# A change to a kernel

A Trainium2 kernel in Tile for eight cores. Each change is traced through the code before it is run; then its result is given, and at the end why.

## The inputs

From the reference program:

~~~python
D_MODEL = 1024
BATCH = 1
SEQ = 1024
DEPTH = 1
MIX_WIDTH = D_MODEL
GDN_WIDTH = MIX_WIDTH // 2
GDN_HEAD_DIM = 64
GDN_HEADS = GDN_WIDTH // GDN_HEAD_DIM
GDN_CHUNK = 64
CONV_K = 5
SGU_WIDTH = MIX_WIDTH - GDN_WIDTH
SGU_GROUPS = 4
SGU_GROUP_DIM = SGU_WIDTH // SGU_GROUPS
SGU_CHUNK = 128
FF_DIM = 4 * D_MODEL
EPS = 1e-6
SPLIT_SIZES = (GDN_WIDTH, GDN_WIDTH, GDN_WIDTH, GDN_WIDTH,
               GDN_HEADS, GDN_HEADS, GDN_HEADS, GDN_HEADS,
               SGU_WIDTH, SGU_WIDTH)
SPLIT_POINTS = tuple(int(s) for s in np.cumsum(SPLIT_SIZES)[:-1])
IN_COLS = sum(SPLIT_SIZES)
kernel_name = "hybrid_gdn_sgu_encoder_block"
_first_inputs = setup_float32
_narrow_inputs = setup_float32
~~~

The reference program's inputs, by name, type and shape, before any split over the cores:

~~~text
x: bfloat16 [1, 1024, 1024]
norm_mix: bfloat16 [1, 1024]
w_in: bfloat16 [1, 1024, 3104]
conv_w: bfloat16 [1, 5, 1536]
a_log_fwd: bfloat16 [1, 8]
dt_bias_fwd: bfloat16 [1, 8]
a_log_bwd: bfloat16 [1, 8]
dt_bias_bwd: bfloat16 [1, 8]
gdn_norm: bfloat16 [1, 64]
sgu_v_norm: bfloat16 [1, 4, 128]
sgu_w: bfloat16 [1, 4, 128, 128]
sgu_b: bfloat16 [1, 4, 128]
sgu_out_norm: bfloat16 [1, 4, 128]
w_out: bfloat16 [1, 1024, 1024]
norm_ffn: bfloat16 [1, 1024]
w_ff1: bfloat16 [1, 1024, 4096]
w_ff2: bfloat16 [1, 4096, 1024]
norm_final: bfloat16 [1024]
~~~

## The kernel

This version passes the check below. Parts that the changes do not touch are left out, as marked.

~~~python
from contextlib import ExitStack
import numpy as np
import ml_dtypes
from concourse import bass, mybir
AF = mybir.ActivationFunctionType
ALU = mybir.AluOpType
AX = mybir.AxisListType
BF = mybir.dt.bfloat16
F32 = mybir.dt.float32
EPS = 1e-6
LEVELS = (1, 2, 4, 8, 16, 32)
def input_shard_spec():
# ... lines 13 to 19 left out
def _consts():
    i = np.arange(128)
    same = (i[:, None] // 64) == (i[None, :] // 64)
# ... lines 23 to 26 left out
    c = np.arange(64)[None, :]
    parts = {
# ... lines 29 to 32 left out
        "ones_bd": same,
        "uc0": pm <= c,
        "uc1": pm >= c,
        "mb0": np.where(c >= pm, 0.0, -1000.0),
        "mb1": np.where(c <= pm, 0.0, -1000.0),
        "i64": pm == c,
    }
    for b in LEVELS:
        for d in range(2):
            cc = np.array([x for x in range(64) if (x // b) % 2 == d])[None, :]
            parts["nm%d_%d" % (b, d)] = -1.0 * ((pm // (2 * b) == cc // (2 * b)) & ((pm // b) % 2 == 1 - d))
    off, cols, at = {}, [], 0
    for k, v in parts.items():
        v = np.asarray(v, dtype=np.float32)
        off[k] = (at, v.shape[1])
        cols.append(v)
        at += v.shape[1]
    early = [eq, i[:, None] == (i[None, :] + 64) % 128, (i[:, None] // 64) == np.arange(2)[None, :]]
    early = np.concatenate([np.asarray(v, dtype=np.float32) for v in early], axis=1)
    return np.concatenate(cols, axis=1).astype(ml_dtypes.bfloat16), off, early.astype(ml_dtypes.bfloat16)
def kernel(tc, ins, outs):
    nc = tc.nc
    carr, coff, iarr = _consts()
    cdram = nc.inline_tensor(carr, name="kconsts")
    idram = nc.inline_tensor(iarr, name="kident")
    x = ins["x"][0]
    w_in = ins["w_in"][0].rearrange("(k p) c -> p k c", p=128)
    ET = mybir.EngineType
    with ExitStack() as es:
        pool = es.enter_context(tc.sbuf_pool(name="sb", bufs=1))
        pp = es.enter_context(tc.psum_pool(name="ps", bufs=8))
# ... lines 64 to 74 stand in the diff
            return wpool.tile(shape, BF, name=name, tag="w")
        V, A, G, T = nc.vector, nc.scalar, nc.gpsimd, nc.tensor
        mm = T.matmul
        wg = S("wg", [128, 8, 256])
        wgate_all = S("wgate_all", [128, 8, 32])
        xT_ = [W("xT%d" % h, [128, 4, 1024]) for h in range(2)]
        def xT(k):
            return xT_[k // 4][:, k % 4, :]
        cst = S("cst", [128, carr.shape[1]])
        ident_t = S("ident", [128, 258])
        ident, swap, oneblk = ident_t[:, 0:128], ident_t[:, 128:256], ident_t[:, 256:258]
        nmr = S("nmr", [8, 128])
        rows = S("rows", [16, 128])
# ... lines 88 to 90 left out
        vg_bc = S("vg_bc", [128, 512])
        nfin_bc = S("nfin_bc", [128, 1024])
        xo = S("xo", [128, 1024])
        sgw = S("sgw", [128, 4, 128])
        w_sv = W("w_sv", [128, 8, 512])
        w_su = W("w_su", [128, 8, 512])
        w_out = [W("wout%d" % h, [128, 4, 1024]) for h in range(2)]
        w1 = [W("w1_%d" % f, [128, 8, 512]) for f in range(8)]
        def C(key):
            a, n = coff[key]
            return cst[:, a:a + n]
# ... lines 102 to 115 stand in the diff
        cw = ins["conv_w"][0]
        G.dma_start(out=cwr[:], in_=cw.rearrange("t (j c) -> t j c", j=3)[:, :, bass.ds(pid_g * 64, 64)])
        G.dma_start(out=wgate_all[:], in_=w_in[:, :, 2048:2080])
# ... lines 119 to 125 stand in the diff
        nc.sync.dma_start(out=rows[8:12, :], in_=ins["sgu_out_norm"][0])
        nc.sync.dma_start(out=rows[12:16, :], in_=ins["sgu_b"][0])
        nc.sync.dma_start(out=sgw[:], in_=ins["sgu_w"][0].rearrange("g t s -> t g s"))
        nc.sync.dma_start(out=gdn_bc[:], in_=ins["gdn_norm"][0:1, :].to_broadcast([128, 64]))
        nc.sync.dma_start(out=vg_bc[:], in_=ins["sgu_v_norm"][0:1].rearrange("a g c -> a (g c)").to_broadcast([128, 512]))
        for h in range(2):
            nc.sync.dma_start(out=w_out[h][:], in_=ins["w_out"][0].rearrange("(k p) c -> p k c", p=128)[:, 4 * h:4 * h + 4, :])
        for f in range(8):
            nc.sync.dma_start(out=w1[f][:], in_=ins["w_ff1"][0].rearrange("(k p) c -> p k c", p=128)[:, :, f * 512:(f + 1) * 512])
            if f == 3:
                nc.sync.dma_start(out=nfin_bc[:], in_=ins["norm_final"][:].unsqueeze(0).to_broadcast([128, 1024]))
        def bc8(ap, n=64):
            return ap.unsqueeze(1).to_broadcast([128, 8, n])
        def sc64(ap):
            return ap.unsqueeze(2).to_broadcast([128, 8, 64])
        epsb = S("epsb", [128, 1], F32)
        ones1 = S("ones1", [128, 1])
        onesm = S("onesm", [128, 128])
        V.memset(epsb[:], EPS)
        V.memset(ones1[:], 1.0)
        V.memset(onesm[:], 1.0)
        def warm(ps, n):
            for _ in range(n):
                mm(ps[:], lhsT=zz[:, 0:128], rhs=zz[:], start=True, stop=True)
        wps = PS([128, 512], name="warm")
        warm(wps, 6)
        nps = PS([128, 8], name="nps")
        nT = S("nT", [128, 8], F32)
        mm(nps[:], lhsT=nmr[:], rhs=ident[0:8, 0:8], start=True, stop=True)
        V.tensor_copy(nT[:], nps[:])
        warm(wps, 5)
        wgs = S("wgs", [128, 8, 256])
# ... lines 158 to 160 left out
        G.tensor_copy(wgate[:], wgate_all[:].rearrange("p k (g h) -> p k g h", h=8)[:, :, :, bass.ds(pid_g, 1)].rearrange("p k g h -> p k (g h)"))
        V.memset(sgn[:, 0:2], -1.0)
        V.memset(sgn[:, 2:4], 1.0)
        Q_, K_, V_, Z_ = range(4)
        ss_b = PS([128, 8], name="ss")
        gt_b = PS([128, 8, 4], name="gt")
        pj = [PS([128, 512], name="pj%d" % j) for j in range(4)]
        rT = S("rT", [128, 16], F32)
        cwT = S("cwT", [128, 3, 5], F32)
        cdiag = S("cdiag", [128, 3, 5, 128])
        xdiag = S("xdiag", [128, 3, 5, 128])
        xoT = S("xoT", [128, 8, 128])
        swT = S("swT", [128, 4, 128])
        xss = S("xss", [128, 1], F32)
        xr = S("xr", [128, 1], F32)
        ea = S("ea", [128, 2], F32)
        junk = S("junk", [128, 1024])
        mm(ss_b[:], lhsT=zz[:, 0:128], rhs=zz[:, 0:8], start=True, stop=False)
        mm(gt_b[:].rearrange("p a b -> p (a b)"), lhsT=zz[:, 0:128], rhs=zz[:, 0:32], start=True, stop=False)
        def gates(k):
            for t in range(8):
                mm(gt_b[:, t, :], lhsT=xT(k)[:, t * 128:(t + 1) * 128], rhs=wgate2[:, k, :], start=False, stop=False, skip_group_check=True)
        for k in range(8):
# ... lines 184 to 194 stand in the diff
                    for r in (0, 64):
                        mm(cps[r:r + 64, j, :], lhsT=cwr[:, j, :], rhs=ident[0:5, 0:5], start=True, stop=True)
                V.tensor_scalar(cwT[:], cps[:], 0.5, None, op0=ALU.mult)
                V.tensor_mul(wgate2[:], wgate[:], sgn[:].unsqueeze(1).to_broadcast([128, 8, 4]))
                V.tensor_mul(wgate2[:], wgate2[:], nT[:].unsqueeze(2).to_broadcast([128, 8, 4]))
            if k >= 3:
                gates(k - 3)
        for j in (K_, V_, Q_):
            for t in range(5):
# ... lines 204 to 210 stand in the diff
        mm(gt_b[:].rearrange("p a b -> p (a b)"), lhsT=zz[:, 0:128], rhs=zz[:, 0:32], start=False, stop=True)
        lnx = S("lnx", [128, 8], F32)
        rstd = S("rstd", [128, 8], F32)
        rstb = S("rstb", [128, 8])
        A.activation(ea[:], par[:, 0:2], AF.Exp)
        A.activation(lnx[:], ss_b[:], AF.Ln, bias=epsb[:], scale=1.0 / 1024)
        A.activation(rstb[:], lnx[:], AF.Exp, scale=-0.5)
        A.activation(rstd[:], lnx[:], AF.Exp, scale=-0.5)
        rb = S("rb", [128, 512])
        rbp = PS([128, 512], name="rbp")
        for t in range(4):
# ... lines 222 to 229 stand in the diff
        V.tensor_add(gy[:, :, 2:4], gy[:, :, 2:4], par[:, 2:4].unsqueeze(1).to_broadcast([128, 8, 2]))
        A.activation(ga[:], gy[:], AF.Abs)
        A.activation(ga[:], ga[:], AF.Exp, scale=-1.0)
        A.activation(ga[:], ga[:], AF.Ln, bias=1.0)
        A.preload_act_table_set("exp_and_others")
        xp = S("xp", [128, 4, 516])
        G.memset(xp[:, :, 0:2], 0.0)
        G.memset(xp[:, :, 514:516], 0.0)
        def xpm(j):
            V.tensor_mul(xp[:, j, 2:514], pj[j][:], rb[:])
        xpm(K_)
        sp = S("sp", [128, 8, 4], F32)
        V.scalar_tensor_tensor(sp[:], gy[:], 0.0, ga[:], op0=ALU.max, op1=ALU.add)
        gf = S("gf", [128, 4, 8], F32)
        ghi = S("ghi", [128, 4, 8])
        glo = S("glo", [128, 4, 8])
        for d in range(2):
            V.tensor_scalar(gf[:, d, :], sp[:, :, 2 + d], ea[:, d:d + 1], -1.0, op0=ALU.mult, op1=ALU.mult)
        V.tensor_scalar(gf[:, 2:4, :], sp[:, :, 0:2].rearrange("p t d -> p d t"), -1.0, None, op0=ALU.mult)
# ... lines 249 to 259 stand in the diff
            cp = PS([128, 512], name="cp%d" % j)
            for t in range(5):
                mm(cp[:], lhsT=cdiag[:, j, t, :], rhs=xp[:, j, t:t + 512], start=(t == 0), stop=(t == 4))
            for (t, n) in ((4, 2), (3, 1)):
                mm(cp[0:64, 512 - n:512], lhsT=xdiag[:, j, t, 0:64], rhs=xp[:, j, 2:2 + n], start=False, stop=True, skip_group_check=True)
            for (t, n) in ((0, 2), (1, 1)):
                mm(cp[64:128, 0:n], lhsT=xdiag[:, j, t, 64:128], rhs=xp[:, j, 514 - n:514], start=False, stop=True, skip_group_check=True)
            return cp
        def tanh(j, cp):
# ... lines 269 to 288 stand in the diff
            for t in range(4):
                mm(ssn[j][:, t, :], lhsT=sq[:, j, t * 128:(t + 1) * 128], rhs=oneblk, start=True, stop=True)
        def ss8(j):
            return ssn[j][:].rearrange("p t h -> p h t")
        def v8(ap):
            return ap.rearrange("p (h t) -> p h t", h=2)
        def gram(src):
            dst = [PS([128, 4, 64], name="gram") for _ in range(2)]
            for t in range(4):
                for (h, r) in ((0, 0), (1, 64), (0, 64), (1, 0)):
# ... lines 299 to 324 stand in the diff
        MT = S("MT", [128, 2, 8, 64])
        for d in range(2):
# ... lines 327 to 334 stand in the diff
            for n, j in enumerate((a, b)):
                for t in range(4):
                    T.transpose(tp[:, n, t, :], act[:, j, t * 128:(t + 1) * 128], ident)
            return tp
        def untok(eng, tp, n, j):
            src = tp[:, n].rearrange("p t (h c) -> p t h c", h=2)
            dst = tok[:, j].rearrange("p (h t) c -> p t h c", h=2)
            (eng.tensor_copy if eng is V else eng.copy)(dst, src)
        quads = [(p, r) for p in range(8) for r in (0, 64)]
        Xs = [S("xs%d" % d, [128, 8, 64]) for d in range(2)]
        Ts = [S("ts%d" % d, [128, 8, 64]) for d in range(2)]
        E = {}
        for d in range(2):
            G.tensor_copy(Xs[d][:], bc8(i64))
            G.tensor_copy(Ts[d][:], bc8(i64))
        for b in LEVELS:
# ... lines 351 to 390 stand in the diff
        kg = [S("kg%d" % d, [128, 8, 64]) for d in range(2)]
        kd = [S("kd%d" % d, [128, 8, 64]) for d in range(2)]
        dq = [S("dq%d" % d, [128, 8, 64]) for d in range(2)]
# ... lines 394 to 408 stand in the diff
                G.tensor_mul(dq[d][:], bc8(i64), sc64(ecum[:, d, 0, :]))
            G.tensor_mul(sq[:, Q_], act[:, Q_], act[:, Q_])
            G.tensor_mul(zg[:], z_tok, bc8(gdn_bc[:]))
        def half(ap, b, which):
            return ap.rearrange("p (g two b) -> p g two b", two=2, b=b)[:, :, which, :]
        def half8(ap, b, which):
            return ap.rearrange("p t (g two b) -> p (t g) two b", two=2, b=b)[:, :, which, :]
        def sgu_proj(dst, w, ks):
            for k in ks:
                mm(dst[:], lhsT=xoT[:, k, :], rhs=w[:, k, :], start=(k == 0), stop=(k == 7))
        def level(b):
            last = b == LEVELS[-1]
            mx = []
            for d in range(2):
                ps = PS([128, 8, 32], name="mx%d" % d)
                for (p, r) in quads:
                    mm(ps[r:r + 64, p, :], lhsT=MT[r:r + 64, d, p, :], rhs=half(Xs[d][r:r + 64, p, :], b, d), start=True, stop=True)
                mx.append(ps)
            for d in range(2):
                V.tensor_mul(E[b, d][:].rearrange("p t (g two b) -> p t g two b", two=2, b=b)[:, :, :, d, :],
                             mx[d][:].rearrange("p t (g b) -> p t g b", b=b),
                             C("nm%d_%d" % (b, d)).rearrange("p (g b) -> p g b", b=b).unsqueeze(1).to_broadcast([128, 8, 32 // b, b]))
            yield
            for d in range(2):
                if not last:
                    for (p, r) in quads:
                        mm(half(XP[d][r:r + 64, p, :], b, d), lhsT=Ts[d][r:r + 64, p, :], rhs=half(E[b, d][r:r + 64, p, :], b, d), start=False, stop=True, skip_group_check=True)
                for (p, r) in quads:
                    mm(half(TP[d][r:r + 64, p, :], b, 1 - d), lhsT=E[b, d][r:r + 64, p, :], rhs=half(Ts[d][r:r + 64, p, :], b, 1 - d), start=False, stop=True, skip_group_check=True)
                if not last:
                    A.copy(half8(Xs[d][:], b, d), half8(XP[d][:], b, d))
                if d == 0:
                    A.copy(half8(Ts[d][:], b, 1 - d), half8(TP[d][:], b, 1 - d))
# ... lines 442 to 465 stand in the diff
                ps = PS([128, 4, 128])
                for p4 in range(4):
                    p = hh * 4 + p4
                    for (o, rhs) in ((0, vn), (64, kg[d])):
                        for r in (0, 64):
                            mm(ps[r:r + 64, p4, o:o + 64], lhsT=Ts[d][r:r + 64, p, :], rhs=rhs[r:r + 64, p, :], start=True, stop=True)
                if hh == 0:
# ... lines 473 to 478 stand in the diff
            return uw[r:r + 64, d, p, 64:128]
        PT = S("PT", [128, 2, 8, 64])
        PN = S("PN", [128, 8, 64])
        QQ = S("QQ", [128, 2, 8, 64])
        WQ = S("WQ", [128, 2, 8, 64])
        p1 = [PS([128, 8, 64]) for _ in range(2)]
        pn = PS([128, 8, 64])
        for p in range(8):
            for d in range(2):
                for hh in range(2):
                    o, r = d * 64, ((hh + d) % 2) * 64
                    h = r // 64
                    mm(p1[h][o:o + 64, p, :], lhsT=i64[r:r + 64, :], rhs=dg[d][r:r + 64, p, :], start=True, stop=False)
                    mm(p1[h][o:o + 64, p, :], lhsT=NW(d, p, r), rhs=kd[d][r:r + 64, p, :], start=False, stop=True)
            for d in range(2):
                o = r = d * 64
                mm(pn[o:o + 64, p, :], lhsT=i64[r:r + 64, :], rhs=dg[d][r:r + 64, p, :], start=True, stop=False)
                mm(pn[o:o + 64, p, :], lhsT=kd[d][r:r + 64, p, :], rhs=NW(d, p, r), start=False, stop=True)
        A.copy(PN[:], pn[:])
        V.tensor_copy(PT[:, 0], p1[0][:])
        A.copy(PT[:, 1], p1[1][:])
        p2 = [PS([128, 8, 64]) for _ in range(2)]
        for p in range(8):
            for d in range(2):
                for hh in range(2):
                    o, r = d * 64, ((hh + d) % 2) * 64
# ... lines 505 to 513 stand in the diff
                mm(b1[o:o + 64, p, :], lhsT=PN[o:o + 64, p, :], rhs=PT[o:o + 64, e, p, :], start=True, stop=True)
        for p in range(8):
            for d in range(2):
                o, e = d * 64, 1 - d
                mm(b2[o:o + 64, p, :], lhsT=PT[o:o + 64, e, p, :], rhs=QQ[o:o + 64, d, p, :], start=True, stop=False)
# ... lines 519 to 584 stand in the diff
                mm(op[h * 64:h * 64 + 64, p, :], lhsT=WQ[:, h, p, :], rhs=ST[:, p, :], start=False, stop=True, skip_group_check=True)
        osq = S("osq", [128, 8, 64], F32)
        osb = S("osb", [128, 8, 64])
        sso = S("sso", [128, 8], F32)
        for h in range(2):
            A.activation(osq[:, 4 * h:4 * h + 4, :], op[:, 4 * h:4 * h + 4, :], AF.Square)
            V.tensor_reduce(sso[:, 4 * h:4 * h + 4], osq[:, 4 * h:4 * h + 4, :], axis=AX.X, op=ALU.add)
        ms = S("ms", [128, 8], F32)
# ... lines 593 to 599 stand in the diff
        A.activation(fl[:], fl[:], AF.Exp, scale=-0.5, bias=ln64[:, 1:2])
        V.tensor_mul(y[:], y1[:], sc64(fl[:]))
        yt = S("yt", [128, 8, 64])
        with tc.collective(replica_groups=[list(range(8))], shared_outs=[yt[:]], sems=1) as cc:
# ... lines 604 to 646 stand in the diff
        for f in range(8):
            V.tensor_copy(w2[f][0:1, 0, 0:1], yt[0:1, 0, 0:1])
            nc.sync.dma_start(out=w2[f][:], in_=ins["w_ff2"][0].rearrange("(k p) c -> p k c", p=128)[:, 4 * f:4 * f + 4, :])
# ... lines 650 to 657 stand in the diff
                    tp = PS([128, 4, 128], BF)
                    for k in range(4):
                        T.transpose(tp[:, k, :], x2b[:, (4 * n + k) * 128:(4 * n + k + 1) * 128], ident)
                    V.tensor_mul(hT[:, 4 * n:4 * n + 4, :], tp[:], rT[:, 4 * n:4 * n + 4].unsqueeze(2).to_broadcast([128, 4, 128]))
                x2 = S("x2", [128, 1024], F32)
                for n in range(2):
                    V.tensor_add(x2[:, n * 512:(n + 1) * 512], xw[n][:], xo[:, n * 512:(n + 1) * 512])
        x2s = S("x2s", [128, 3], F32)
        junk2 = S("junk2", [128, 1024])
        hr = S("hr", [128, 1], F32)
        for n in range(2):
            A.activation(junk2[:, n * 512:(n + 1) * 512], x2[:, n * 512:(n + 1) * 512], AF.Square, accum_out=x2s[:, n:n + 1])
        V.tensor_add(x2s[:, 2:3], x2s[:, 0:1], x2s[:, 1:2])
        A.activation(hr[:], x2s[:, 2:3], AF.Ln, scale=1.0 / 1024, bias=epsb[:])
        A.activation(hr[:], hr[:], AF.Exp, scale=-1.0)
        ffT = S("ffT", [128, 32, 128])
        for f4 in range(8):
            ps = PS([128, 4, 128])
            for j in range(4):
                for k in range(8):
                    mm(ps[:, j, :], lhsT=w1[f4][:, k, j * 128:(j + 1) * 128], rhs=hT[:, k, :], start=(k == 0), stop=(k == 7))
            rl = R("rl", [128, 4, 128])
            A.activation(rl[:], ps[:], AF.Relu)
            V.tensor_mul(ffT[:, f4 * 4:f4 * 4 + 4, :], rl[:], rl[:])
        ys = [PS([128, 512]) for _ in range(2)]
        for f in range(32):
            for n in range(2):
                mm(ys[n][:], lhsT=ffT[:, f, :], rhs=w2[f // 4][:, f % 4, n * 512:(n + 1) * 512], start=(f == 0), stop=(f == 31))
        x3 = S("x3", [128, 1024], F32)
        for n in range(2):
            V.scalar_tensor_tensor(x3[:, n * 512:(n + 1) * 512], ys[n][:], hr[:, 0:1], x2[:, n * 512:(n + 1) * 512], op0=ALU.mult, op1=ALU.add)
        x3s = S("x3s", [128, 3], F32)
        for n in range(2):
            A.activation(junk2[:, n * 512:(n + 1) * 512], x3[:, n * 512:(n + 1) * 512], AF.Square, accum_out=x3s[:, n:n + 1])
        V.tensor_add(x3s[:, 2:3], x3s[:, 0:1], x3s[:, 1:2])
# ... lines 693 to 699 stand in the diff
        for h, ob in enumerate((oall, oal2)):
            with tc.collective(replica_groups=[list(range(8))], shared_outs=[ob[:]], sems=1) as cc:
                (recv,) = cc.sems
                inc = cc.remote_dma_broadcast_einops(ob[:], ot[:, h * 512:(h + 1) * 512], remote_sem=recv, repeat="R p f -> S p R f")
                cc.wait_inc(recv, inc, acquire=[ob[:]])
            nc.sync.dma_start(out=outs[0][0].rearrange("(r p) d -> p r d", p=128)[:, :, h * 512:(h + 1) * 512], in_=ob[:])
~~~

## The check

Each version is built for the chip and then run in the instruction-level simulator with its race detector on. The run must end, and the outputs must be finite and agree with the reference within bounds. A version can fail by a data race, a semaphore race, a deadlock, NaN or inf, wrong values, a read of memory that it has not written, or a refusal by the build. The simulator fills memory that was never written with NaN and refuses most reads of bytes that still belong to an earlier tile. Tile gives a tile its slot at its first write; tiles of one tag take their slots in the order in which the code first writes them, while other ready work may be reordered; a deadlock over slots is found when the kernel is built.

## Change 1, to the kernel above

~~~diff
--- before.py
+++ after.py
@@ -64,11 +64,11 @@
         rpool = es.enter_context(tc.sbuf_pool(name="rot", bufs=2))
         wpool = es.enter_context(tc.sbuf_pool(name="wpool", bufs=11))
         es.enter_context(tc.manual_schedule(engines={ET.PE, ET.Activation, ET.DVE, ET.SP}))
-        OFF = {"ot": "th2", "osq": "th0", "sj": "th3", "WQ": "cdiag", "QQ": "xdiag", "PT": "wgs", "mixT": "th1", "vnr": "dr0", "gn": "dr1", "gated": "junk", "junk2": "junk", "hT": "act", "ffT": "u1", "wg": "u1", "xp": "u2", "x2": "u2", "x2b": "tok", "x3": "uw2", "uw": "uw2"}
+        OFF = {"osq": "th0", "sj": "th3", "svr": "th1", "svg": "dr1", "WQ": "cdiag", "QQ": "xdiag", "PT": "wgs", "mixT": "th2", "vnr": "dr0", "gn": "xs0", "gated": "junk", "junk2": "junk", "hT": "act", "ffT": "u1", "wg": "u1", "xp": "u2", "x2": "u2", "x2b": "tok", "x3": "uw2", "uw": "uw2"}
         def S(name, shape, dt=BF):
             return pool.tile(shape, dt, name=name, tag=OFF.get(name, name))
         def R(name, shape, dt=BF):
-            return rpool.tile(shape, dt, name=name, tag=name)
+            return rpool.tile(shape, dt, name=name, tag={"rl": "xsq", "ot": "xsum"}.get(name, name))
         def PS(shape, dt=F32, name="ps"):
             return pp.tile(shape, dt, name=name, tag="ps")
         def W(name, shape):
@@ -102,14 +102,17 @@
         i64 = C("i64")
         for k in range(8):
             nc.sync.dma_start_transpose(out=xT(k), in_=x[:, k * 128:(k + 1) * 128])
-        pid_s = nc.sync.partition_id()
-        nc.scalar.dma_start(out=nmr[:], in_=ins["norm_mix"][0].rearrange("(k p) -> k p", p=128))
-        nc.scalar.dma_start(out=ident_t[:], in_=idram[:, :])
+            if k == 4:
+                pid_s = nc.sync.partition_id()
+                nc.sync.dma_start(out=xo[:], in_=x[bass.ds(pid_s * 128, 128), :])
         pid_a = nc.scalar.partition_id()
         pid_g = nc.gpsimd.partition_id()
         w_head = w_in[:, :, 0:2048].rearrange("p k (j c) -> p k j c", j=4)[:, :, :, bass.ds(pid_a * 64, 64)]
         for k in range(8):
             nc.scalar.dma_start(out=wg[:, k, :].rearrange("p (j c) -> p j c", j=4), in_=w_head[:, k])
+            if k == 0:
+                nc.scalar.dma_start(out=nmr[:], in_=ins["norm_mix"][0].rearrange("(k p) -> k p", p=128))
+                nc.scalar.dma_start(out=ident_t[:], in_=idram[:, :])
         A.preload_act_table_set("natural_log_exp_and_others")
         zz = S("zz", [128, 512])
         V.memset(zz[:], 0.0)
@@ -119,7 +122,6 @@
         for j, nm in enumerate(("a_log_fwd", "a_log_bwd", "dt_bias_fwd", "dt_bias_bwd")):
             G.dma_start(out=par[:, j:j + 1], in_=ins[nm][0:1, 0:1].to_broadcast([128, 1]))
         nc.sync.dma_start(out=cst[:], in_=cdram[:, :])
-        nc.sync.dma_start(out=xo[:], in_=x[bass.ds(pid_s * 128, 128), :])
         nc.sync.dma_start(out=w_sv[:], in_=w_in[:, :, 2592:3104])
         nc.sync.dma_start(out=w_su[:], in_=w_in[:, :, 2080:2592])
         nc.sync.dma_start(out=rows[0:8, :], in_=ins["norm_ffn"][0].rearrange("(k p) -> k p", p=128))
@@ -184,11 +186,24 @@
             V.tensor_scalar(wgs[:, k, :], wg[:, k, :], nT[:, k:k + 1], None, op0=ALU.mult)
             xsq = R("xsq", [128, 1024])
             V.tensor_mul(xsq[:], xT(k), xT(k))
+            if k % 4:
+                xs = R("xsum", [128, 1024])
+                V.tensor_add(xs[:], xsum[:], xsq[:])
+                xsum = xs
+            else:
+                xsum = xsq
             for j in (K_, V_, Q_, Z_):
                 for h in range(2):
                     mm(pj[j][h * 64:h * 64 + 64, :], lhsT=wgs[:, k, j * 64:(j + 1) * 64], rhs=xT(k)[:, h * 512:(h + 1) * 512], start=(k == 0), stop=(k == 7))
-            for t in range(8):
-                mm(ss_b[:, t:t + 1], lhsT=xsq[:, t * 128:(t + 1) * 128], rhs=ones1[:], start=False, stop=False, skip_group_check=True)
+            if k % 4 == 3:
+                for t in range(8):
+                    mm(ss_b[:, t:t + 1], lhsT=xsum[:, t * 128:(t + 1) * 128], rhs=ones1[:], start=False, stop=False, skip_group_check=True)
+            if k == 7:
+                mm(ss_b[:], lhsT=zz[:, 0:128], rhs=zz[:, 0:8], start=False, stop=True)
+            if k == 6:
+                tpx = PS([128, 8, 128], BF, name="tpx")
+                for kk in range(8):
+                    T.transpose(tpx[:, kk, :], xo[:, kk * 128:(kk + 1) * 128], ident)
             if k == 2:
                 cps = PS([128, 3, 5], name="cps")
                 for j in range(3):
@@ -204,7 +219,7 @@
                 A.mul(cdiag[:, j, t, :], ident, cwT[:, j, t:t + 1])
             for t, lo in ((4, 0), (3, 0), (0, 64), (1, 64)):
                 A.mul(xdiag[:, j, t, lo:lo + 64], swap[:, lo:lo + 64], cwT[:, j, t:t + 1])
-        mm(ss_b[:], lhsT=zz[:, 0:128], rhs=zz[:, 0:8], start=False, stop=True)
+        V.tensor_mul(xoT[:], tpx[:], nT[:].unsqueeze(2).to_broadcast([128, 8, 128]))
         gates(5)
         gates(6)
         gates(7)
@@ -222,8 +237,9 @@
             for h in range(2):
                 mm(rbp[h * 64:h * 64 + 64, t * 128:(t + 1) * 128], lhsT=rstb[:, h * 4 + t:h * 4 + t + 1].to_broadcast([128, 64]), rhs=ident, start=True, stop=True)
         A.copy(rb[:], rbp[:])
-        wps = PS([128, 512], name="warm")
-        warm(wps, 5)
+        svp = PS([128, 512], name="svp")
+        for k in range(8):
+            mm(svp[:], lhsT=xoT[:, k, :], rhs=w_sv[:, k, :], start=(k == 0), stop=(k == 7))
         gy = S("gy", [128, 8, 4], F32)
         ga = S("ga", [128, 8, 4], F32)
         V.tensor_mul(gy[:], gt_b[:], rstd[:].unsqueeze(2).to_broadcast([128, 8, 4]))
@@ -249,11 +265,9 @@
         V.tensor_copy(ghi[:], gf[:])
         V.tensor_sub(glo[:], gf[:], ghi[:])
         dr = [S("dr%d" % d, [128, 8, 64]) for d in range(2)]
+        xpm(V_)
         V.tensor_mul(dr[0][:], bc8(C("uc0")), sc64(ghi[:, 0, :]))
         G.tensor_mul(dr[1][:], bc8(C("uc1")), sc64(ghi[:, 1, :]))
-        xpm(V_)
-        xpm(Q_)
-        xpm(Z_)
         act = S("act", [128, 4, 512])
         th = [S("th%d" % j, [128, 512], F32) for j in range(4)]
         def conv(j):
@@ -269,20 +283,6 @@
             A.activation(th[j][:], cp[:], AF.Tanh)
         def silu(j, cp):
             V.scalar_tensor_tensor(act[:, j, :], th[j][:], 1.0, cp[:], op0=ALU.add, op1=ALU.mult)
-        cpk = conv(K_)
-        cum = PS([128, 2, 3, 8], name="cum")
-        for d in range(2):
-            for n, key in enumerate(("ui%d" % d, "ls%d" % d, "ones_bd")):
-                mm(cum[:, d, n, :], lhsT=C(key), rhs=ghi[:, d, :], start=True, stop=False)
-                mm(cum[:, d, n, :], lhsT=C(key), rhs=glo[:, d, :], start=False, stop=True)
-        ecum = S("ecum", [128, 2, 3, 8], F32)
-        gam = S("gam", [128, 2, 8, 64])
-        beta = S("beta", [128, 2, 8], F32)
-        tanh(K_, cpk)
-        silu(K_, cpk)
-        cpv = conv(V_)
-        sq = S("sq", [128, 2, 512])
-        V.tensor_mul(sq[:, K_], act[:, K_], act[:, K_])
         ssn = {}
         def sumsq(j):
             ssn[j] = PS([128, 4, 2], name="ssn")
@@ -299,26 +299,40 @@
                     c0 = t * 128 + r
                     mm(dst[h][r:r + 64, t, :], lhsT=act[h * 64:h * 64 + 64, K_, c0:c0 + 64], rhs=act[h * 64:h * 64 + 64, src, c0:c0 + 64], start=True, stop=True)
             return dst
-        gg = gram(K_)
-        sumsq(K_)
+        cpk = conv(K_)
+        tanh(K_, cpk)
+        silu(K_, cpk)
+        sq = S("sq", [128, 2, 512])
+        V.tensor_mul(sq[:, K_], act[:, K_], act[:, K_])
+        ecum = S("ecum", [128, 2, 3, 8], F32)
+        gam = S("gam", [128, 2, 8, 64])
+        beta = S("beta", [128, 2, 8], F32)
+        dps = []
         for d in range(2):
             dp = PS([128, 8, 64], name="dp%d" % d)
             mm(dp[:], lhsT=ident, rhs=bc8(C("mb%d" % d)), start=True, stop=False)
             mm(dp[:], lhsT=ident, rhs=sc64(ghi[:, 2 + d, :]), start=False, stop=False)
             mm(dp[:], lhsT=ident, rhs=sc64(glo[:, 2 + d, :]), start=False, stop=False)
             mm(dp[:], lhsT=C("ls%d" % d), rhs=dr[d][:], start=False, stop=True)
+            if d == 0:
+                gg = gram(K_)
+                sumsq(K_)
             A.activation(gam[:, d], dp[:], AF.Exp)
-        tanh(V_, cpv)
-        cpq = conv(Q_)
-        tanh(Q_, cpq)
-        A.activation(th[Z_][:], xp[:, Z_, 2:514], AF.Tanh, scale=0.5)
+        cum = PS([128, 2, 3, 8], name="cum")
+        for d in range(2):
+            for n, key in enumerate(("ui%d" % d, "ls%d" % d, "ones_bd")):
+                mm(cum[:, d, n, :], lhsT=C(key), rhs=ghi[:, d, :], start=True, stop=False)
+                mm(cum[:, d, n, :], lhsT=C(key), rhs=glo[:, d, :], start=False, stop=True)
         A.activation(ecum[:], cum[:], AF.Exp)
         A.activation(beta[:], gf[:, 2:4, :], AF.Exp)
-        A.preload_act_table_set("natural_log_exp_and_others")
+        svr = S("svr", [128, 512], F32)
+        A.copy(svr[:], svp[:])
         rk = S("rk", [128, 8], F32)
         ske = S("ske", [128, 8], F32)
         V.tensor_scalar(v8(ske[:]), ss8(K_), EPS, None, op0=ALU.add)
         V.reciprocal(rk[:], ske[:])
+        kn = S("kn", [128, 8], F32)
+        lns = S("lns", [128, 2, 8], F32)
         G1 = S("G1", [128, 8, 64])
         for h in range(2):
             V.tensor_mul(G1[:, 4 * h:4 * h + 4], gg[h][:], rk[:, 4 * h:4 * h + 4].unsqueeze(2).to_broadcast([128, 4, 64]))
@@ -327,8 +341,8 @@
             V.tensor_mul(MT[:, d], gam[:, d], G1[:])
         lam = S("lam", [128, 2, 8], F32)
         V.tensor_mul(lam[:], beta[:], rk[:].unsqueeze(1).to_broadcast([128, 2, 8]))
-        G.tensor_mul(th[Z_][:], th[Z_][:], xp[:, Z_, 2:514])
-        G.tensor_add(act[:, Z_], th[Z_][:], xp[:, Z_, 2:514])
+        xpm(Q_)
+        xpm(Z_)
         tok = S("tok", [128, 4, 8, 64])
         def totok(a, b):
             tp = PS([128, 2, 4, 128], BF, name="tp")
@@ -351,40 +365,42 @@
             for d in range(2):
                 E[b, d] = S("E%d_%d" % (b, d), [128, 8, 64])
                 G.memset(E[b, d][:], 0.0)
-        kn = S("kn", [128, 8], F32)
-        lns = S("lns", [128, 2, 8], F32)
         kqs = S("kqs", [128, 8, 64])
         q_tok, z_tok, k_tok, v_tok = tok[:, Q_], tok[:, Z_], tok[:, K_], tok[:, V_]
-        A.activation(v8(lns[:, K_, :]), ss8(K_), AF.Ln, bias=epsb[:])
-        A.activation(kn[:], lns[:, K_, :], AF.Exp, scale=0.5)
         XP = [PS([128, 8, 64], name="XP%d" % d) for d in range(2)]
         TP = [PS([128, 8, 64], name="TP%d" % d) for d in range(2)]
         for d in range(2):
             mm(XP[d][:], lhsT=ident, rhs=bc8(i64), start=True, stop=True)
             mm(TP[d][:], lhsT=ident, rhs=bc8(i64), start=True, stop=True)
-        def side0():
-            silu(V_, cpv)
-            silu(Q_, cpq)
-        def side1():
+        cps2 = {}
+        def do_conv(j):
+            cps2[j] = conv(j)
+            tanh(j, cps2[j])
+        def do_silu(j):
+            silu(j, cps2[j])
+        def do_z():
+            A.activation(th[Z_][:], xp[:, Z_, 2:514], AF.Tanh, scale=0.5)
+            G.tensor_mul(th[Z_][:], th[Z_][:], xp[:, Z_, 2:514])
+            G.tensor_add(act[:, Z_], th[Z_][:], xp[:, Z_, 2:514])
+        def do_lns():
+            A.preload_act_table_set("natural_log_exp_and_others")
+            A.activation(lns[:, K_, :], ske[:], AF.Ln)
+            A.activation(kn[:], lns[:, K_, :], AF.Exp, scale=0.5)
+            A.activation(junk[:], xo[:], AF.Square, accum_out=xss[:])
+            A.activation(xr[:], xss[:], AF.Ln, scale=1.0 / 1024, bias=epsb[:])
+            A.activation(xr[:], xr[:], AF.Exp, scale=-0.5)
+        def tok_kv():
             tkv = totok(K_, V_)
             untok(V, tkv, 0, K_)
             untok(A, tkv, 1, V_)
-        def side2():
+        def gram_q():
             kq = gram(Q_)
             for h in range(2):
                 A.copy(kqs[:, 4 * h:4 * h + 4], kq[h][:])
-        def side3():
+        def tok_qz():
             tqz = totok(Q_, Z_)
             untok(A, tqz, 0, Q_)
             untok(A, tqz, 1, Z_)
-        def side4():
-            tp = PS([128, 8, 128], BF, name="tp")
-            for kk in range(8):
-                T.transpose(tp[:, kk, :], xo[:, kk * 128:(kk + 1) * 128], ident)
-            V.tensor_mul(xoT[:], tp[:], nT[:].unsqueeze(2).to_broadcast([128, 8, 128]))
-            A.activation(junk[:], xo[:], AF.Square, accum_out=xss[:])
-            A.activation(xr[:], xss[:], AF.Ln, scale=1.0 / 1024, bias=epsb[:])
-            A.activation(xr[:], xr[:], AF.Exp, scale=-0.5)
         vn = S("vn", [128, 8, 64])
         nec = S("nec", [128, 2, 8], F32)
         dl = S("dl", [128, 2, 8], F32)
@@ -394,15 +410,17 @@
         dg = [S("dg%d" % d, [128, 8, 64]) for d in range(2)]
         atT = S("atT", [128, 2, 8, 64])
         zg = S("zg", [128, 8, 64])
-        def chunk_operands():
-            G.tensor_scalar(nec[:], ecum[:, :, 0, :], -1.0, None, op0=ALU.mult)
-            G.tensor_mul(dl[:], ecum[:, :, 1, :], lam[:])
+        G.tensor_scalar(nec[:], ecum[:, :, 0, :], -1.0, None, op0=ALU.mult)
+        G.tensor_mul(dl[:], ecum[:, :, 1, :], lam[:])
+        for d in range(2):
+            G.tensor_mul(dg[d][:], bc8(i64), sc64(ecum[:, d, 2, :]))
+        def operands1():
+            for d in range(2):
+                G.tensor_mul(kg[d][:], k_tok, sc64(nec[:, d, :]))
             G.tensor_mul(vn[:], v_tok, sc64(kn[:]))
             for d in range(2):
-                G.tensor_mul(kg[d][:], k_tok, sc64(nec[:, d, :]))
-            for d in range(2):
                 G.tensor_mul(kd[d][:], k_tok, sc64(dl[:, d, :]))
-                G.tensor_mul(dg[d][:], bc8(i64), sc64(ecum[:, d, 2, :]))
+        def operands2():
             G.tensor_mul(kqs[:], kqs[:], sc64(rk[:]))
             for d in range(2):
                 G.tensor_mul(atT[:, d], gam[:, d], kqs[:])
@@ -442,24 +460,21 @@
                 else:
                     V.tensor_copy(half8(Ts[d][:], b, 1 - d), half8(TP[d][:], b, 1 - d))
             yield
-        fill = {}
-        fill[1] = ([side0], [side1])
-        fill[2] = ([side2], [side3])
-        fill[4] = ([side4], [])
-        fill[8] = ([lambda: sgu_proj(svp, w_sv, range(0, 4))], [lambda: sgu_proj(svp, w_sv, range(4, 6))])
-        fill[16] = ([lambda: sgu_proj(svp, w_sv, range(6, 8)), lambda: sgu_proj(sup, w_su, range(0, 2))], [lambda: sgu_proj(sup, w_su, range(2, 4))])
-        fill[32] = ([lambda: sgu_proj(sup, w_su, range(4, 6))], [lambda: sgu_proj(sup, w_su, range(6, 8))])
+        fill = {
+            1: ([lambda: do_conv(V_)], []),
+            2: ([lambda: do_silu(V_), lambda: do_conv(Q_)], [do_z]),
+            4: ([lambda: do_silu(Q_), tok_kv], [do_lns, operands1]),
+            8: ([gram_q], [tok_qz]),
+            16: ([], []),
+            32: ([], []),
+        }
         for b in LEVELS:
-            if b == 8:
-                svp = PS([128, 512], name="svp")
-                sup = PS([128, 512], name="sup")
-            if b == 4:
-                chunk_operands()
             g = level(b)
             for part in range(2):
                 next(g)
                 for fn in fill[b][part]:
                     fn()
+        operands2()
         uw = S("uw", [128, 2, 8, 128])
         for d in range(2):
             for hh in range(2):
@@ -473,6 +488,8 @@
                     V.tensor_copy(uw[:, d, 0:4, :], ps[:])
                 else:
                     A.copy(uw[:, d, 4:8, :], ps[:])
+        sup = PS([128, 512], name="sup")
+        sgu_proj(sup, w_su, range(4))
         def U(d, p, r):
             return uw[r:r + 64, d, p, 0:64]
         def NW(d, p, r):
@@ -505,9 +522,17 @@
                     mm(p2[r // 64][o:o + 64, p, :], lhsT=kd[d][r:r + 64, p, :], rhs=U(d, p, r), start=True, stop=True)
         V.tensor_copy(QQ[:, 0], p2[0][:])
         A.copy(QQ[:, 1], p2[1][:])
+        p3 = [PS([128, 8, 64], name="p3") for _ in range(2)]
+        for p in range(8):
+            for d in range(2):
+                for hh in range(2):
+                    o, r = d * 64, ((hh + d) % 2) * 64
+                    h = r // 64
+                    mm(p3[h][o:o + 64, p, :], lhsT=q_tok[r:r + 64, p, :], rhs=dq[d][r:r + 64, p, :], start=True, stop=False)
+                    mm(p3[h][o:o + 64, p, :], lhsT=NW(d, p, r), rhs=atT[r:r + 64, d, p, :], start=False, stop=True)
         P2 = S("P2", [128, 8, 64])
         Q2 = S("Q2", [128, 8, 64])
-        b1, b2 = PS([128, 8, 64]), PS([128, 8, 64])
+        b1, b2 = PS([128, 8, 64], name="b1"), PS([128, 8, 64], name="b2")
         for p in range(8):
             for d in range(2):
                 o, e = d * 64, 1 - d
@@ -519,66 +544,70 @@
                 mm(b2[o:o + 64, p, :], lhsT=i64[o:o + 64, :], rhs=QQ[o:o + 64, e, p, :], start=False, stop=True)
         A.copy(P2[:], b1[:])
         V.tensor_copy(Q2[:], b2[:])
+        A.copy(WQ[:, 0], p3[0][:])
+        A.copy(WQ[:, 1], p3[1][:])
         ST = S("ST", [128, 8, 64])
         G.memset(ST[0:64, 0, :], 0.0)
         G.memset(ST[64:128, 7, :], 0.0)
         su = S("su", [128, 4, 128])
         sv = S("sv", [128, 4, 128])
-        op = PS([128, 8, 64])
-        p3 = [PS([128, 8, 64]) for _ in range(2)]
-        w2p = PS([128, 8, 64])
+        vss = S("vss", [128, 2, 4], F32)
+        vr = S("vr", [128, 2, 4], F32)
+        s2 = S("s2", [128, 8], F32)
+        ln64 = S("ln64", [128, 2], F32)
+        G.memset(ln64[:, 0:1], -float(np.log(64.0)))
+        G.memset(ln64[:, 1:2], -0.5 * float(np.log(64.0)) - float(np.log(2.0)))
         def scan(s):
             pf, pb = s, 7 - s
-            ps = PS([128, 64])
+            ps = PS([128, 64], name="scan")
             mm(ps[0:64, :], lhsT=P2[0:64, pf, :], rhs=ST[0:64, pf, :], start=True, stop=True)
             mm(ps[64:128, :], lhsT=P2[64:128, pb, :], rhs=ST[64:128, pb, :], start=True, stop=True)
             V.tensor_add(ST[0:64, pf + 1, :], ps[0:64, :], Q2[0:64, pf, :])
             V.tensor_add(ST[64:128, pb - 1, :], ps[64:128, :], Q2[64:128, pb, :])
-        def wq(p):
-            for d in range(2):
-                for hh in range(2):
-                    o, r = d * 64, ((hh + d) % 2) * 64
-                    h = r // 64
-                    mm(p3[h][o:o + 64, p, :], lhsT=q_tok[r:r + 64, p, :], rhs=dq[d][r:r + 64, p, :], start=True, stop=False)
-                    mm(p3[h][o:o + 64, p, :], lhsT=NW(d, p, r), rhs=atT[r:r + 64, d, p, :], start=False, stop=True)
-        def o_intra(p):
-            for d in range(2):
-                for r in (0, 64):
-                    mm(op[r:r + 64, p, :], lhsT=atT[r:r + 64, d, p, :], rhs=U(d, p, r), start=False, stop=True, skip_group_check=True)
+        A.preload_act_table_set("gelu_and_others")
         scan(0)
-        for p in range(8):
-            wq(p)
-        A.copy(WQ[:, 0], p3[0][:])
-        A.copy(WQ[:, 1], p3[1][:])
+        sgu_proj(sup, w_su, range(4, 6))
+        A.activation(sv[:].rearrange("p a b -> p (a b)"), svr[:], AF.Gelu, scale=xr[:])
+        svg = S("svg", [128, 4, 128])
+        G.tensor_mul(svg[:].rearrange("p a b -> p (a b)"), sv[:].rearrange("p a b -> p (a b)"), vg_bc[:])
         scan(1)
-        mm(op[:].rearrange("p a b -> p (a b)"), lhsT=zz[:, 0:128], rhs=zz[:], start=True, stop=True)
-        for p in range(8):
-            o_intra(p)
+        sgu_proj(sup, w_su, range(6, 8))
+        A.activation(su[:].rearrange("p a b -> p (a b)"), sup[:], AF.Gelu, scale=xr[:])
         scan(2)
-        sumsq(Q_)
-        A.activation(v8(lns[:, Q_, :]), ss8(Q_), AF.Ln, bias=epsb[:])
-        s2 = S("s2", [128, 8], F32)
-        ln64 = S("ln64", [128, 2], F32)
-        G.memset(ln64[:, 0:1], -float(np.log(64.0)))
-        G.memset(ln64[:, 1:2], -0.5 * float(np.log(64.0)) - float(np.log(2.0)))
-        A.activation(s2[:], lns[:, Q_, :], AF.Exp, scale=-1.0, bias=ln64[:, 0:1])
-        scan(3)
+        w2p = PS([128, 8, 64], name="w2p")
         for p in range(8):
             for d in range(2):
                 o, e = d * 64, 1 - d
                 mm(w2p[o:o + 64, p, :], lhsT=PN[o:o + 64, p, :], rhs=WQ[o:o + 64, e, p, :], start=True, stop=True)
-        scan(4)
+        op = PS([128, 8, 64], name="op")
+        scan(3)
+        mm(op[:].rearrange("p a b -> p (a b)"), lhsT=zz[:, 0:128], rhs=zz[:], start=True, stop=True)
         for d in range(2):
             o, e = d * 64, 1 - d
             for p in range(8):
                 mm(op[e * 64:e * 64 + 64, p, :], lhsT=WQ[o:o + 64, e, p, :], rhs=QQ[o:o + 64, d, p, :], start=False, stop=True, skip_group_check=True)
         A.copy(WQ[0:64, 1], w2p[0:64])
         A.copy(WQ[64:128, 0], w2p[64:128])
-        A.preload_act_table_set("gelu_and_others")
-        A.activation(sv[:].rearrange("p a b -> p (a b)"), svp[:], AF.Gelu, scale=xr[:])
-        A.activation(su[:].rearrange("p a b -> p (a b)"), sup[:], AF.Gelu, scale=xr[:])
+        scan(4)
+        def o_intra(ps_):
+            for p in ps_:
+                for d in range(2):
+                    for r in (0, 64):
+                        mm(op[r:r + 64, p, :], lhsT=atT[r:r + 64, d, p, :], rhs=U(d, p, r), start=False, stop=True, skip_group_check=True)
+        o_intra(range(4))
         A.preload_act_table_set("natural_log_exp_and_others")
         scan(5)
+        o_intra(range(4, 8))
+        sumsq(Q_)
+        A.activation(v8(lns[:, Q_, :]), ss8(Q_), AF.Ln, bias=epsb[:])
+        A.activation(s2[:], lns[:, Q_, :], AF.Exp, scale=-1.0, bias=ln64[:, 0:1])
+        rps = PS([128, 16], name="rps")
+        mm(rps[:], lhsT=rows[:], rhs=ident[0:16, 0:16], start=True, stop=True)
+        A.copy(rT[:], rps[:])
+        tps = PS([128, 4, 128], BF, name="tps")
+        for g in range(4):
+            T.transpose(tps[:, g, :], sgw[:, g, :], ident)
+        A.copy(swT[:], tps[:])
         scan(6)
         for p in range(8):
             for h in range(2):
@@ -593,7 +622,12 @@
         fl = S("fl", [128, 8], F32)
         y1 = S("y1", [128, 8, 64])
         y = S("y", [128, 8, 64])
+        sj = S("sj", [128, 4, 128], F32)
+        def group_sq(src, n):
+            for g in range(4):
+                A.activation(sj[:, g, :], src[:, g, :], AF.Square, accum_out=vss[:, n, g:g + 1])
         V.tensor_mul(ms[:], s2[:], sso[:])
+        group_sq(sv, 0)
         A.activation(ms[:], ms[:], AF.Ln, scale=1.0 / 64, bias=epsb[:])
         V.tensor_mul(y1[:], op[:], zg[:])
         V.tensor_add(fl[:], ms[:], lns[:, Q_, :])
@@ -604,43 +638,33 @@
             (recv,) = cc.sems
             inc = cc.remote_dma_broadcast_einops(yt[:], y[:], remote_sem=recv, rearrange="R p S f -> S p R f")
             cc.wait_inc(recv, inc, acquire=[yt[:]])
-        sj = S("sj", [128, 4, 128], F32)
-        vss = S("vss", [128, 2, 4], F32)
-        vr = S("vr", [128, 2, 4], F32)
-        rps = PS([128, 16])
-        mm(rps[:], lhsT=rows[:], rhs=ident[0:16, 0:16], start=True, stop=True)
-        V.tensor_copy(rT[:], rps[:])
-        tp = PS([128, 4, 128], BF)
-        for g in range(4):
-            T.transpose(tp[:, g, :], sgw[:, g, :], ident)
-        V.tensor_copy(swT[:], tp[:])
-        A.activation(sj[:], sv[:], AF.Square)
-        V.tensor_reduce(vss[:, 0, :], sj[:], axis=AX.X, op=ALU.add)
         A.activation(vr[:, 0, :], vss[:, 0, :], AF.Ln, scale=1.0 / 128, bias=epsb[:])
         A.activation(vr[:, 0, :], vr[:, 0, :], AF.Exp, scale=-0.5)
         vnr = S("vnr", [128, 4, 128])
         for g in range(4):
-            V.scalar_tensor_tensor(vnr[:, g, :], sv[:, g, :], vr[:, 0, g:g + 1], vg_bc[:, g * 128:(g + 1) * 128], op0=ALU.mult, op1=ALU.mult)
-        mp = PS([128, 4, 128])
+            V.tensor_scalar(vnr[:, g, :], svg[:, g, :], vr[:, 0, g:g + 1], None, op0=ALU.mult)
+        wps = PS([128, 512], name="warm")
+        warm(wps, 8)
+        mp = PS([128, 4, 128], name="mp")
         for g in range(4):
             mm(mp[:, g, :], lhsT=swT[:, g, :], rhs=vnr[:, g, :], start=True, stop=True)
         gated = S("gated", [128, 4, 128], F32)
         for g in range(4):
             V.scalar_tensor_tensor(gated[:, g, :], mp[:, g, :], rT[:, 12 + g:13 + g], su[:, g, :], op0=ALU.add, op1=ALU.mult)
-        A.activation(sj[:], gated[:], AF.Square)
-        V.tensor_reduce(vss[:, 1, :], sj[:], axis=AX.X, op=ALU.add)
+        group_sq(gated, 1)
         A.activation(vr[:, 1, :], vss[:, 1, :], AF.Ln, scale=1.0 / 128, bias=epsb[:])
         A.activation(vr[:, 1, :], vr[:, 1, :], AF.Exp, scale=-0.5)
         gn = S("gn", [128, 4, 128])
         V.tensor_mul(gn[:], gated[:], vr[:, 1, :].unsqueeze(2).to_broadcast([128, 4, 128]))
         mixT = S("mixT", [128, 8, 128])
+        warm(wps, 6)
         w2 = [W("w2_%d" % f, [128, 4, 1024]) for f in range(8)]
-        xw = [PS([128, 512]) for _ in range(2)]
-        tpy = PS([128, 4, 128], BF)
+        xw = [PS([128, 512], name="xw") for _ in range(2)]
+        tpy = PS([128, 4, 128], BF, name="tpy")
         for c in range(4):
             T.transpose(tpy[:, c, :], yt[:, 2 * c:2 * c + 2, :].rearrange("p a b -> p (a b)"), ident)
-        A.copy(mixT[:, 0:4, :], tpy[:])
-        tpg = PS([128, 4, 128], BF)
+        V.tensor_copy(mixT[:, 0:4, :], tpy[:])
+        tpg = PS([128, 4, 128], BF, name="tpg")
         for g in range(4):
             T.transpose(tpg[:, g, :], gn[:, g, :], ident)
         V.tensor_mul(mixT[:, 4:8, :], tpg[:], rT[:, 8:12].unsqueeze(2).to_broadcast([128, 4, 128]))
@@ -650,8 +674,11 @@
             if f == 0:
                 x2b = S("x2b", [128, 1024])
                 for n in range(2):
-                    for c in range(8):
-                        mm(xw[n][:], lhsT=mixT[:, c, :], rhs=w_out[c // 4][:, c % 4, n * 512:(n + 1) * 512], start=(c == 0), stop=(c == 7))
+                    for c in range(4):
+                        mm(xw[n][:], lhsT=mixT[:, c, :], rhs=w_out[0][:, c, n * 512:(n + 1) * 512], start=(c == 0), stop=False)
+                for n in range(2):
+                    for c in range(4, 8):
+                        mm(xw[n][:], lhsT=mixT[:, c, :], rhs=w_out[1][:, c - 4, n * 512:(n + 1) * 512], start=False, stop=(c == 7))
                     V.tensor_add(x2b[:, n * 512:(n + 1) * 512], xw[n][:], xo[:, n * 512:(n + 1) * 512])
                 hT = S("hT", [128, 8, 128])
                 for n in range(2):
@@ -693,7 +720,7 @@
         fr = S("fr", [128, 1], F32)
         A.activation(fr[:], x3s[:, 2:3], AF.Ln, scale=1.0 / 1024, bias=epsb[:])
         A.activation(fr[:], fr[:], AF.Exp, scale=-0.5)
-        ot = S("ot", [128, 1024])
+        ot = R("ot", [128, 1024])
         V.scalar_tensor_tensor(ot[:], x3[:], fr[:, 0:1], nfin_bc[:], op0=ALU.mult, op1=ALU.mult)
         oall = W("oall", [128, 8, 512])
         oal2 = W("oal2", [128, 8, 512])
~~~

### Trace

1. The hunks, in order.
- `OFF` and `R`: `svr`→th1, `svg`→dr1, `mixT`→th2, `gn`→xs0; `rl` joins rotating tag `xsq`, `ot` joins new tag `xsum`.
- Head DMAs: `xo` goes between the transposes on SP; `nmr` and `ident_t` follow `wg` k=0 on ACT.
- k loop: `xsum` chain, `ss_b` fed at k=3 and 7 and closed at k=7, `tpx` transposes at k=6.
- After it: `xoT`; `svp` projection in place of a warm-up.
- `xpm(Q_)` and `xpm(Z_)` move later; conv K, dp, gram, cum are reordered; `svr` holds the SGU value.
- Side work is regrouped into `fill`; `lns` K reads `ske`.
- `sup` is split into three parts; p3 is whole before b1; scan, w2p, op, o_intra are reordered.
- rps and tps move up; `group_sq` uses accum_out; `vnr` comes from `svg`; two warm-ups; xw is split by c.

2. Space. `xsum` adds 2 × 2048 bytes, the old `rl` tag gives back 2 × 1024: +2048 net. `svr` and `svg` borrow slots.
- wpool: 11 × 8192 = 90112. rpool: 8192.
- sb, inputs and constants: u1 8192, wgate_all 512, cst about 2688 (four 128-column entries assumed in the omitted lines), ident 516, nmr, rows, cwr, par, gdn_bc about 1040, vg/nfin/xo/sgw 6144, zz 1024, small ones about 294: 20410.
- Front: wgs 4096, gate weights 136, rT/cwT 124, cdiag+xdiag 7680, xoT+swT 3072, junk 2048, small 96, rb 1024, gy/ga 256, u2 4128, gate tiles 384: 23044, giving 43454.
- Middle: act 4096, dr 2048, th 8192, ecum/gam/beta 2304, sq 2048, G1/MT/rk/ske/lam 3200, tok 4096, Xs/Ts 4096, E 12288, kqs/kn/lns 1120, vn/nec/dl 1152, kg/kd/dq/dg 8192, atT/zg 3072: 55904, giving 99358.
- Tail: uw2 4096, PN 1024, P2/Q2/ST 3072, su/sv 2048, osb 1024, y1/y/yt 3072, small about 230: 14566, giving about 113924.

The total is about 212230, plus some 350 if small tiles round to 32 bytes. The Trainium skill's SBUF page gives about 208 KiB usable. It fits by a few hundred bytes, with omitted lines estimated. No overflow is shown, but this is a real residual risk.

3. Shared SBUF slots: does an old tenant have a later reader? th1 is `th[K_]`, last read by `silu(K_, cpk)`, before `A.copy(svr[:], svp[:])`. dr1 is last read by the dp1 matmul, long before `svg`. xs0 is last read at level 32, before `gn`. th2 is last read by `do_silu(V_)`, before `mixT`. Borrowers are no larger than the slots (`svr` 2048, `svg` and `gn` 1024, `mixT` 2048). Closed.

4. The `xsum` chain with two slots. k=0: `xsum = xsq`. k=1: xs1 (s0) reads xsq0 and xsq1. k=2: xsq2 reuses xsq0's slot after the k=1 add; xs2 is s1. k=3: xs3 takes s0 after xs2's read, and PE sums it. k=4 restarts; xs5 is s1; xs6 needs s0, so DVE waits for the k=3 ss matmuls. Those need `wgs` k=3 and xs3, both earlier on DVE: no cycle. k=7's xs7 feeds the second sum. Both halves accumulate in `ss_b` after the start=True zero matmul, and `stop=True` comes after the last sum. The bf16 roundings are small relative errors spread over 1024 columns. Closed on values.

5. PSUM, 8 slots, front. Warm, nps, ss, gt and four pj fill 8. cps takes a released slot; tpx at k=6 another: ss, gt, 4 pj, tpx are 7. rbp follows, with cps freed by the `cwT` read. svp then finds ss_b's slot, released by the `lnx` read. `xo` is issued after `xT(4)` and depends on no compute, so the k=6 transposes cannot block for ever. tpx is 8×128 bf16 = 2048 bytes, one bank.

6. PSUM, middle. Before conv K, svp, pjQ and pjZ are live; pjK and pjV were read by `xpm`. Adding cpk, dp0, two grams and ssn makes exactly 8, and gram needs `silu(K_)`, which frees cpk. dp1: dp0 is freed by the d=0 Exp. cum: svp, pjQ, pjZ, 2 grams, ssn, dp1, cum = 8, the highest point. Could XP/TP starve? ACT frees dp1, cum and svp; DVE frees ssn by `ske`, grams by `G1`, pj by `xpm(Q_)`/`xpm(Z_)`, none of which waits on XP. `lns` now reads `ske`, so ssn does not linger. Closed.

7. Levels. XP and TP hold 4. Level 1: two mx freed by the E multiply, then cpV. Level 2: 4 + cpV + 2 mx = 7; silu V frees cpV, cpQ comes. Level 4: 7 again, silu Q, then tp. Level 8: 4 plus two grams, then tp. Nothing exceeds 8.

8. Producers in the regrouped work. `kn` is written in `do_lns`, then read in `operands1`; `k_tok` and `v_tok` come from `tok_kv` earlier in level 4. `kqs` (level 8), `z_tok` and `q_tok` (`tok_qz`) precede `operands2`, which writes `atT` before p3. `ske` carries EPS already, in (h t) order through `v8`, matching flat `lns[:, K_, :]`. Tanh for V, Q and Z precedes the switch in `do_lns`, and the exp set includes tanh. `xr` is written there, before the Gelu. Closed.

9. Late PSUM. sup, 2 p1, pn, 2 p2, 2 p3 = 8; b1 waits for a release, and its operands `PN` and `PT` already come from the copies that free pn and p1. p3 waits only for `WQ` copies behind `P2`, which needs b1, not p3. Scan tiles follow. sup ends with Gelu su. w2p, op, scan, ssn, rps, tps stay below 8.

10. Does the new op order lose a sum or overlap row tiles? The zz matmul sets the whole bank with start=True; all later adds use start=False. The cross products read WQ[0:64,1] and WQ[64:128,0] before the two `A.copy(WQ...)` overwrite them. The TensorE page warns about different row tiles on one bank × quadrant: the last cross products come from row 64 into partitions 0:64, and `o_intra` then writes them from row 0. `scan(4)` lies between, and its second matmul uses row 64, so it queues behind the last cross product; matmuls start and complete in order. No collision follows from the code.

11. Tail. `svg` is sv times `vg_bc`, then `vr` in `vnr`: the old product. `group_sq` fills each vss column with accum_out as a fresh output, in the xss form. xw sums c=0..3 then 4..7 with one start and one stop per bank. The warm tile is written only, and released at its last write. GpSimd operands (`sv`, `vg_bc`, `svg`) are SBUF.

12. wpool: 14 tiles precede w2 on 11 slots. w2_0 takes w_su's slot after `sup` ends. w2_1 and w2_2 take the w_out slots after both xw halves, inside f=0. w2_3 to w2_7 need w1_0 to w1_4 read. DVE waits there before any `ffT` multiply; PE needs five ps tiles, and xw, tpy, tpg and tp are free by then, so 8 slots suffice even with ACT stopped. No deadlock.

13. SP mixes a plain DMA with transposes on one issuing engine; the DMA page says a transpose next to ordinary DMAs needs nothing. Closed.

14. Weighing. The tightest new place is cum at exactly eight banks, closed by the `gam` d=0 Exp that frees dp0. The riskiest new access is `svr` on th1, closed by `silu(K_, cpk)`. The remaining doubt is the narrow SBUF total. The forecast is a pass.

Verdict before the run: it passes the check (chance of passing: 80 in 100).

### Result

The version failed with a data race.

~~~text
concourse.bass_interp.WorkerRaceCondition: Worker process crashed during simulation: 1 (exit code 1), 2 (exit code 1), 3 (exit code 1), 4 (exit code 1), 5 (exit code 1), 6 (exit code 1), 7 (exit code 1), 8 (exit code 1)
Worker 1 raised bass_rust.PsumBankConflict: PSUM bank conflict (core 0): PE WRITE(op_1739) and the earlier PE WRITE(op_1739) both use PSUM bank 5, partitions 0-31, and nothing orders them: the earlier instruction is PE instruction #2380 and engine PE is only synchronized with PE instructions through #2346. PSUM collision: two Tensor Engine matmuls from different row tiles (stationary operands at SBUF partitions 64 and 0, tiling mode 64x64) write the same PSUM bank quadrant (partitions 0-63 and 0-63) without ordering. The PE array runs different row tiles of one tiling mode concurrently; on trn [cut]
Prior Instruction I-1761 :  PE Matmult out=[dt.float32@op_1739_set+448:[[512, 64], [1, 64]]] in=[dt.bfloat16@QQ_1425_set+66496:[[1024, 64], [1, 64]], dt.bfloat16@WQ_1426_set+65984:[[1024, 64], [1, 64]]] start_tensor_calc=False stop_tensor_calc=True tile_size=(64, 64) tile_position=(64, 0) ldweights=False  update:S[PE_88]+=8 layer=timed_kernel
Current Instruction I-1769 :  PE Matmult out=[dt.float32@op_1739_set:[[512, 64], [1, 64]]] in=[dt.bfloat16@uw_1345_set:[[2048, 64], [1, 64]], dt.bfloat16@atT_662_set:[[1024, 64], [1, 64]]] start_tensor_calc=False stop_tensor_calc=True tile_size=(64, 64) tile_position=(0, 0) ldweights=False  layer=timed_kernel
Prior Instruction Traceback:
File "kernel.py", line 588, in kernel
mm(op[e * 64:e * 64 + 64, p, :], lhsT=WQ[o:o + 64, e, p, :], rhs=QQ[o:o + 64, d, p, :], start=False, stop=True, skip_group_check=True)
~~~

## Trying a fix

Both accesses write `op` in one PSUM bank. PE instruction #2380, I-1761, is the last cross product: `WQ` and `QQ` rows from 64 into partitions 0-63 at p=7 (offset 448). I-1769 is the first matmul of `o_intra(range(4))`, from row 0 into the same partitions. Step 10 noticed this pair but took queue order through `scan(4)` as enough, which it is not across row tiles. PE is synchronized only through #2346: `scan(4)` waits for the additions of `scan(3)`, issued before the cross products, and nothing waits for a result issued after them. The change set this off by moving `o_intra` behind the cross products. One repair is a completion wait on PE in between. `scan(5)` supplies one: its matmuls read `ST` written by the `scan(4)` additions, which wait for `scan(4)` matmuls issued after #2380.

~~~diff
--- before.py
+++ after.py
@@ -595,7 +595,7 @@
                     for r in (0, 64):
                         mm(op[r:r + 64, p, :], lhsT=atT[r:r + 64, d, p, :], rhs=U(d, p, r), start=False, stop=True, skip_group_check=True)
-        o_intra(range(4))
         A.preload_act_table_set("natural_log_exp_and_others")
         scan(5)
+        o_intra(range(4))
         o_intra(range(4, 8))
         sumsq(Q_)
~~~

Before its first `o_intra` matmul, PE must wait in `scan(5)` for an addition that follows all cross products, so the row tiles are ordered. The same sums reach `op`, and no tile, slot or byte is added. The second half already follows `scan(5)`, and the closing `ST` products follow the `scan(6)` additions. The printed p1, p2 and p3 banks each keep one row tile. The remaining risk is a fault in the tail that this early stop hid. Chance of passing: 86 in 100.

The patched version passed the check.

The run confirms that waiting through `scan(5)` is enough for the check, bounds on the outputs included; the patched version was not run on a chip. The patch cures the fault. A wait is needed only because both row tiles write one bank: separate PSUM tiles, added together afterwards, would also keep them apart. The patch gives up `o_intra(range(4))` as work between `scan(4)` and `scan(5)`. Another place is the zero matmul and both `o_intra` halves before `scan(3)`, with the cross products and then the `WQ` copies after `scan(4)`; that order was not run.

## Why change 1 failed

The rule is on the Trainium skill's PSUM page: software must synchronize different row tiles of one tiling mode that write one bank and quadrant. Before the change, `o_intra` came before `scan(2)` and the cross products after `scan(4)`, so completion waits lay between.

On a chip this hazard class raises `PSUM_COLLISION` or corrupts sums, but whether this pair overlaps with `scan(4)` between was not run.

The trace in hindsight. Step 10 found the right pair and the right warning, then closed it with "matmuls start and complete in order." It took queue order for synchronization, although the PSUM page, which carries that warning (step 10 wrongly names the TensorE page), asks software to synchronize row tiles. The trace never asked which PE instruction `scan(4)`'s wait reaches.

Step 14 inherits the error by naming `svr` on th1 as the riskiest access. Step 2's space doubt did not come true: the patched version leaves every allocation size and tag unchanged, and it builds and passes.

To carry over, when a reordering puts matmuls of different row tiles of one tiling mode into one PSUM bank and quadrant, trace the wait or explicit drain between them back to the last PE instruction it covers; it must come at or after the earlier writer, and a matmul merely queued between does not count.
